# A change to a kernel

A Trainium2 kernel in raw Bass. Each change is traced through the code before it is run; then its result is given, and at the end why.

## The inputs

From the reference program:

~~~python
D_MODEL = 1024
BATCH = 1
SEQ = 1024
DEPTH = 1
DEC_BATCH = 8
DEC_SEQ = 1
PAST_LEN = 1024
PAGE_SIZE = 128
HEAD_DIM = 64
NSA_HEADS = 8
CMP_BLOCK = 32
SEL_BLOCK = 64
TOP_N = 16
WINDOW = 512
DIFF_HEADS = 4
DIFF_KV_HEADS = 2
DIFF_GROUP = DIFF_HEADS // DIFF_KV_HEADS
DIFF_VDIM = 2 * HEAD_DIM
NSA_WIDTH = NSA_HEADS * HEAD_DIM
DIFF_WIDTH = DIFF_HEADS * DIFF_VDIM
D_FF = ((8 * D_MODEL + 3 * 256 - 1) // (3 * 256)) * 256
Q_BLOCK = 128
CACHE_SIZES = (HEAD_DIM, HEAD_DIM, HEAD_DIM, HEAD_DIM, DIFF_KV_HEADS * 2 * HEAD_DIM, DIFF_KV_HEADS * DIFF_VDIM)
CACHE_W = sum(CACHE_SIZES)
WIN_W = 2 * HEAD_DIM
IN_SIZES = (NSA_WIDTH, CACHE_W, WIN_W, 3 * NSA_HEADS, DIFF_HEADS * 2 * HEAD_DIM, 2 * D_MODEL)
IN_W = sum(IN_SIZES)
FORCE_SCORE = 1e9
NEG_INF = -1e30
EPS = 1e-6
kernel_name = 'nsa_diffattn_gated_merge_step'
~~~

The reference program's inputs, by name, type and shape:

~~~text
x_prompt: float32 [1, 1024, 1024]
x_sample: float32 [8, 1, 1024]
cache_kv: float32 [1, 80, 128, 768]
state_win_kv: float32 [1, 8, 512, 128]
page_table: int32 [8, 8]
c_prompt: float32 [1, 1024]
c_sample: float32 [8, 1024]
w_ada: float32 [1, 1024, 6144]
b_ada: float32 [1, 6144]
norm1_g: float32 [1, 1024]
norm2_g: float32 [1, 1024]
w_in: float32 [1, 1024, 3992]
nsa_q_norm: float32 [1, 64]
nsa_k_norm: float32 [1, 3, 64]
nsa_cmp_wk: float32 [1, 32]
nsa_cmp_wv: float32 [1, 32]
nsa_cmp_pe: float32 [1, 32, 64]
diff_q_norm: float32 [1, 64]
diff_k_norm: float32 [1, 64]
diff_lambda: float32 [1, 4, 64]
diff_subln: float32 [1, 128]
w_br_nsa: float32 [1, 512, 1024]
w_br_diff: float32 [1, 512, 1024]
w_out: float32 [1, 1024, 1024]
w_ffn_in: float32 [1, 1024, 5632]
w_ffn_out: float32 [1, 2816, 1024]
~~~

## The kernel

This version passes the check below. Parts that the changes do not touch are left out, as marked.

~~~python
from contextlib import ExitStack
import numpy as np
import concourse.bass as bass
from concourse import mybir
F32 = mybir.dt.float32
F32R = mybir.dt.float32r
I32 = mybir.dt.int32
ALU = mybir.AluOpType
ACT = mybir.ActivationFunctionType
AX = mybir.AxisListType
ds = bass.ds
P = 128
D = 1024
KD = D // P
SEQ = 1024
TT = SEQ // P
NDEC = 8
NTOK = SEQ + NDEC
NC9 = NDEC + 1
HD = 64
NH = 8
NDH = 4
# ... lines 23 to 30 left out
C_QN, C_CK, C_CV, C_SK, C_SV, C_DK, C_DV, C_WK, C_WV, C_G, C_QD, C_M = np.cumsum(
# ... lines 32 to 55 left out
    def sb(self, name, shape, dt=F32, side=None):
        return self.stack.enter_context(self.nc.sbuf_tensor(f"{self.tag}_{name}", shape, dt, side=side or self.side))
    def ps(self, name, shape, dt=F32):
        return self.stack.enter_context(self.nc.psum_tensor(f"{self.tag}_{name}", shape, dt))
    def sem(self, name):
        self.sems.append(self.nc.alloc_semaphore(f"{self.tag}_{name}"))
        return self.sems[-1]
    def pool_sem(self, name):
        return self.nc.alloc_semaphore(f"{self.tag}_{name}")
def f32(ap):
    return ap.bitcast(F32)
def modulation_and_h(nc, io, g):
    ZC = 486
    NZ = ZW // ZC
    with Scope(nc, "mod") as s:
# ... lines 71 to 76 left out
        junk = s.sb("junk", [P, D])
# ... lines 78 to 87 left out
        c_in, w_in, x_in, xs_in = s.sem("c_in"), [s.sem(f"w_in{i}") for i in range(3)], [s.pool_sem(f"x_in{t}") for t in range(TT)], s.pool_sem("xs_in")
# ... lines 89 to 99 left out
        with nc.Block() as block:
# ... lines 101 to 124 left out
            def _(act):
# ... lines 126 to 137 left out
                for n in range(2 * KD):
# ... lines 139 to 143 left out
                    act.activation(hf[n % 2][:], pt[n % 3][:], ACT.Identity, bias=g.modT[:, k, NDEC:NC9],
                                   scale=aT[:, k, NDEC:NC9]).then_inc(h_sb, 1)
# ... lines 146 to 251 left out
    g.tsel = a.sb("tsel", [P, SEQ])
    g.twin = a.sb("twin", [P, WINDOW + P])
    g.tcmp = a.sb("tcmp", [P, TT * 32])
# ... lines 255 to 401 left out
    g.oss = s.sb("oss", [P, TT, NDH])
    g.G = s.sb("G", [P, TT, 24])
    g.rows_out = s.sem("rows_out")
def prepare_keys(nc, io, g, a):
    g.kkd = a.sb("kkd", [P, 4 * SEQ], F32R)
# ... lines 407 to 410 left out
    with Scope(nc, "keys") as s:
# ... lines 412 to 423 left out
        with nc.Block() as block:
# ... lines 425 to 451 left out
            def low(dve, i):
                dve.wait_ge(khi, i + 1)
                dve.tensor_tensor(g.kk[i][HD:P, :], pk[i % 2][HD:P, :], f32(g.kk[i][HD:P, :]), ALU.subtract).then_inc(klo, 1)
            @block.vector
            def _(dve):
# ... lines 457 to 465 left out
                for i, (c, slot, gain) in enumerate(KEYS):
                    if i >= 1:
                        dve.wait_ge(kd, i)
                    dve.tensor_tensor(knorm[:], g.z[:, 0:TT, c:c + HD],
                                      rs[:, 0:TT, slot:slot + 1].broadcast_to([P, TT, HD]), ALU.mult).then_inc(kn, 1)
# ... lines 471 to 480 left out
                dve.reciprocal(kcs[:], kcs[:]).then_inc(cs, 1)
# ... lines 482 to 489 left out
                dve.tensor_tensor(g.kkc[HD:P, :], pkc[HD:P, :], f32(g.kkc[HD:P, :]), ALU.subtract).then_inc(cs, 1)
def key_chunks(n):
    return [(c, min(n, c + 512)) for c in range(0, n, 512)]
def nsa_attention(nc, io, g):
    TILES = [7, 0, 6, 1, 5, 2, 4, 3]
    NU = 2 * TT
    head_units = [(k, i, 0, 0, (i + 1) * P) if b == 0 else (k, i, 1, max(0, i - 4) * P, (i + 1) * P)
                  for k, i in enumerate(TILES) for b in range(2)]
    units = [(h, *x) for h in range(NH) for x in head_units]
    UT = len(units)
    LAG = 3
    Q_AT, T_AT, V_AT = 10, 4, 5
    items = []
    for u, x in enumerate(units):
        h, at = x[0], u % NU
        if u == 0:
            items.append(("queries", 0))
        if at == 0:
            items.append(("compressed", h))
        if at == T_AT:
            items.append(("turned", h))
        if at == V_AT:
            items.append(("blocks", h))
# ... lines 513 to 520 stand in the diff
    VCOL = (C_SV, C_WV)
    with Scope(nc, "nsa") as s:
        qd = s.sb("qd", [P, TT, 2, HD])
        qhi = [s.sb(f"qhi{i}", [P, SEQ], F32R) for i in range(2)]
        qlo = [s.sb(f"qlo{i}", [P, SEQ], F32R) for i in range(2)]
        prob = [s.sb(f"prob{i}", [P, SEQ]) for i in range(4)]
        probT = [s.sb(f"probT{i}", [P, TT, P]) for i in range(2)]
        nmax = s.sb("nmax", [P, NU])
        total = s.sb("total", [P, NU])
        share = s.sb("share", [P, 2, 2])
        scmp = s.sb("scmp", [P, TT, 32])
        cm = s.sb("cm", [P, TT])
        cs = s.sb("cs", [P, TT])
        pcT = s.sb("pcT", [P, 2, P])
        sc = [s.ps(f"sc{i}", [P, SEQ]) for i in range(2)]
# ... lines 536 to 542 stand in the diff
        c_step, c_exp, c_ev, c_add = (s.sem(n) for n in ("c_step", "c_exp", "c_ev", "c_add"))
        NC = 8
        with nc.Block() as block:
            @block.sync
            def _(sp):
                sp.wait_ge(g.rows_out, 32)
            @block.gpsimd
            def _(pool):
                for h in range(NH):
                    if h:
                        pool.wait_ge(q_ps, h)
                    for d in range(2):
                        pool.tensor_copy(qd[:, :, d, :], g.z[:, 0:TT, C_QN + h * HD:C_QN + (h + 1) * HD]).then_inc(q_dup, 1)
            @block.tensor
            def _(pe):
# ... lines 558 to 563 left out
                def transpose_probs(v):
                    nt = (units[v][5] - units[v][4]) // P
                    pe.wait_ge(p_full, v + 1)
                    for gr in range(groups[v]):
                        if gr == 0:
                            if v:
                                pe.wait_ge(tp_act, v)
                        elif second[v]:
                            pe.wait_ge(tp_dve, second[v])
                        for q in range(4 * gr, min(nt, 4 * gr + 4)):
                            mm = pe.transpose(tp[gr][:, (q - 4 * gr) * P:(q - 4 * gr + 1) * P],
                                              prob[v % 4][:, q * P:(q + 1) * P], g.ident[:])
                        mm.then_inc(tp_full, 1)
                def values(v):
                    h, k, i, b, k0, k1 = units[v]
                    nt = (k1 - k0) // P
                    if b == 0 and v >= 4:
                        pe.wait_ge(o_free, v // 2 - 1)
                    pe.wait_ge(tp_act, v + 1)
                    for gr in range(groups[v]):
                        if gr:
                            pe.wait_ge(tp_dve, second[v] + 1)
                        for q in range(4 * gr, min(nt, 4 * gr + 4)):
# ... lines 587 to 603 stand in the diff
                    if kind == "turned":
                        pe.wait_ge(c_step, x * NC + NC)
                        for half in range(2):
                            mm = pe.transpose(sc[slot][:, half * P:(half + 1) * P],
                                              scmp[:, 4 * half:4 * half + 4, :].rearrange("p t n -> p (t n)"), g.ident[:])
                        mm.then_inc(sc_full, 1)
                    if kind == "blocks":
                        pe.wait_ge(c_ev, x + 1)
                        for half in range(2):
                            mm = pe.matmul(sc[slot][:, half * 4 * HD:(half + 1) * 4 * HD], pcT[:, half, :],
                                           g.vcb[:].rearrange("p a b -> p (a b)"), start=True, stop=True)
                        mm.then_inc(sc_full, 1)
                    if kind == "unit":
                        h, k, i, b, k0, k1 = units[x]
                        score(slot, 0, h, i, k0, k1, g.kk[b]).then_inc(sc_full, 1)
                        if x >= LAG:
                            transpose_probs(x - LAG)
                        if x >= LAG + 1:
                            values(x - LAG - 1)
                for x in range(UT, UT + LAG + 1):
                    if x < UT + LAG:
                        transpose_probs(x - LAG)
                    values(x - LAG - 1)
            @block.scalar
            def _(act):
                def evacuate(v):
                    nt = (units[v][5] - units[v][4]) // P
                    n = min(4, nt)
                    act.wait_ge(tp_full, turned_up_to[v] + 1)
                    if v >= 2:
                        act.wait_ge(pv_done, v - 1)
                    act.activation(probT[v % 2][:, 0:n, :].rearrange("p a b -> p (a b)"), tp[0][:, 0:n * P],
                                   ACT.Copy).then_inc(tp_act, 1)
# ... lines 637 to 643 stand in the diff
                            evacuate(x - LAG)
                        act.wait_ge(biased, x + 1)
                        act.activation(prob[x % 4][:, 0:k1 - k0], prob[x % 4][:, 0:k1 - k0], ACT.Exp, bias=nmax[:, x % NU:x % NU + 1],
                                       scale=-1.0, accum_out=total[:, x % NU:x % NU + 1]).then_inc(p_full, 1)
                        if x % NU == 0:
                            act.wait_ge(c_step, h * NC + 2)
                            act.activation(scmp[:], scmp[:], ACT.Exp).then_inc(c_exp, 1)
                for v in range(UT - LAG, UT):
                    evacuate(v)
            @block.vector
            def _(dve):
                def finish(v):
                    h, k, i, b, k0, k1 = units[v]
                    f, at = v // 2, v % NU - 1
                    dve.wait_ge(pv_done, v + 1)
                    r = share[:, f % 2, :]
                    dve.reciprocal(r, total[:, at:at + 2]).then_inc(shares, 1)
                    dve.wait_ge(shares, 2 * f + 1)
                    dve.tensor_tensor(r, r, g.G[:, i, h * 3 + 1:h * 3 + 3], ALU.mult).then_inc(shares, 1)
                    dve.wait_ge(shares, 2 * f + 2)
                    o = g.z[:, i, C_QN + h * HD:C_QN + (h + 1) * HD]
                    dve.wait_ge(c_add, h + 1)
                    dve.scalar_tensor_tensor(out=o, in0=out[f % 2][:, 0, 0:HD], scalar=share[:, f % 2, 0:1], in1=o,
                                             op0=ALU.mult, op1=ALU.add).then_inc(o_step, 1)
                    dve.wait_ge(o_step, f + 1)
                    dve.scalar_tensor_tensor(out=o, in0=out[f % 2][:, 1, 0:HD], scalar=share[:, f % 2, 1:2], in1=o,
                                             op0=ALU.mult, op1=ALU.add).then_inc(o_free, 1)
                def compressed(h, at):
# ... lines 672 to 675 left out
                    if at == 0:
                        step(dve.tensor_reduce(cm[:], scmp[:], AX.X, ALU.max), 1)
                        dve.tensor_tensor(scmp[:], scmp[:], all32(cm), ALU.subtract).then_inc(c_step, 1)
                    if at == 1:
                        dve.wait_ge(c_exp, h + 1)
                        step(dve.tensor_tensor(scmp[:], scmp[:], g.seen[:].rearrange("p (t n) -> p t n", t=TT), ALU.mult), 3)
                        step(dve.tensor_reduce(cs[:], scmp[:], AX.X, ALU.add), 4)
                    if at == 2:
                        step(dve.tensor_scalar(cm[:], cs[:], 1e-30, None, ALU.max), 5)
                        step(dve.reciprocal(cs[:], cm[:]), 6)
                        step(dve.tensor_tensor(cs[:], cs[:], g.G[:, 0:TT, h * 3:h * 3 + 1].rearrange("p t a -> p (t a)"), ALU.mult), 7)
                        dve.tensor_tensor(scmp[:], scmp[:], all32(cs), ALU.mult).then_inc(c_step, 1)
                def second_half(v):
                    nt = (units[v][5] - units[v][4]) // P
                    dve.wait_ge(tp_full, turned_up_to[v] + 2)
                    if v >= 2:
                        dve.wait_ge(pv_done, v - 1)
                    dve.tensor_copy(probT[v % 2][:, 4:nt, :].rearrange("p a b -> p (a b)"),
                                    tp[1][:, 0:(nt - 4) * P]).then_inc(tp_dve, 1)
                def halve_slopes(t):
                    dve.tensor_scalar(t[:], t[:], 0.5, None, ALU.mult).then_inc(tab, 1)
# ... lines 697 to 723 stand in the diff
                        table = g.tsel if b == 0 else g.twin
                        dve.wait_ge(sc_full, scored[n])
                        if x >= 4:
# ... lines 727 to 734 stand in the diff
                        v = x - LAG - 2
                        if v >= 0 and units[v][3] == 1:
                            finish(v)
                for x in range(UT, UT + LAG + 2):
                    if x < UT + LAG and groups[x - LAG] == 2:
                        second_half(x - LAG)
                    v = x - LAG - 2
                    if units[v][3] == 1:
# ... lines 743 to 757 stand in the diff
        total = s.sb("total", [P, NU])
        share = s.sb("share", [P, TT, 2])
        factor = s.sb("factor", [P, 2])
        oss = g.oss
        junk = [s.sb(f"junk{i}", [P, P]) for i in range(2)]
# ... lines 763 to 774 stand in the diff
            o = g.z[:, :, C_QD + j * 2 * HD:C_QD + (j + 1) * 2 * HD]
            eng.wait_ge(o_inv, 1 if j < NDH - 1 else 2)
            eng.tensor_tensor(o, o, oss[:, :, j:j + 1].broadcast_to([P, TT, 2 * HD]), ALU.mult).then_inc(o_norm, 1)
            eng.wait_ge(o_norm, 2 * j + 1)
            eng.tensor_tensor(o, o, g.subln[:].unsqueeze(1).broadcast_to([P, TT, 2 * HD]), ALU.mult).then_inc(o_norm, 1)
        with nc.Block() as block:
# ... lines 781 to 955 stand in the diff
                normalise_head(dve, NDH - 1)
T_CMP, T_SN, T_S, T_FIRST, T_MAP, T_IDX, T_SUM, T_END = np.cumsum(
    [0, 32, 4, 2, 2, 2, 15, 16]).tolist()
def decode_table():
    r = np.arange(16)
    t = np.zeros((16, T_END), np.float32)
    slope_a = 2.0 ** -(r % 8 + 1.0)
    t[:, T_CMP:T_SN] = slope_a[:, None] * (32 * np.arange(32) + 31 - PAST)
    t[:, T_SN:T_S] = r[:, None] // 4 == np.arange(4)
    t[:, T_S:T_FIRST] = r[:, None] // 8 == np.arange(2)
    t[:, T_FIRST:T_MAP] = r[:, None] == 8 * np.arange(2)
    t[:, T_MAP:T_IDX] = r[:, None] % 4 // 2 == np.arange(2)
    t[:, T_IDX:T_SUM] = np.arange(1, 16)
    t[:, T_SUM:T_END] = r[:, None] // 8 == r[None, :] // 8
    return t
def merge_branches(nc, io, g):
    KB = NH * HD // P
    with Scope(nc, "br") as s:
# ... lines 974 to 983 left out
        NU = 4 * KB + 1
# ... lines 985 to 997 left out
        with nc.Block() as block:
            @block.sync
            def _(sp):
                with sp.Fori(0, KD // 2) as i:
                    for j in range(2):
                        n = i * 2 + j
                        sp.wait_ge(raw_free, n + 1)
                        sp.dma_start(raw[j][:, 0:KB, :], w_a[:, :, ds(n * P, P)]).then_inc(w_in[j], 16)
                        sp.dma_start(raw[j][:, KB:2 * KB, :], w_b[:, :, ds(n * P, P)]).then_inc(w_in[j], 16)
                        sp.wait_ge(gate_free, n + 1)
                        sp.dma_start(gate[j], gate_v[ds(n * P, P), :, :]).then_inc(gate_in[j], 16)
# ... lines 1009 to 1011 left out
            def _(act):
                for u in range(NU):
                    act.wait_ge(oT_ps, u + 1)
                    act.activation(oT(u)[1], oT(u)[0], ACT.Copy).then_inc(oT_hi_done, 1)
# ... lines 1016 to 1089 left out
def output_and_norm(nc, io, g):
    NU = TT + 1
    with Scope(nc, "out") as s:
# ... lines 1093 to 1099 left out
        junk = raw[0][:, 0:4, :].rearrange("p a b -> p (a b)")
# ... lines 1101 to 1122 left out
        with nc.Block() as block:
# ... lines 1124 to 1142 left out
            def _(act):
# ... lines 1144 to 1147 left out
                for t in order:
# ... lines 1149 to 1160 left out
                    elif t != "decode":
                        for k in range(KD):
# ... lines 1163 to 1167 left out
                            act.activation(hf[u % 2][:], pt[u % 3][:], ACT.Identity, bias=g.modT[:, 3 * KD + k, NDEC:NC9],
                                           scale=aT[:, k, NDEC:NC9]).then_inc(h_sb, 1)
# ... lines 1170 to 1263 left out
def feed_forward(nc, io, g):
    NF = D_FF // P
    NU = TT + 1
    NO = 3 * KD
    with Scope(nc, "ffn") as s:
# ... lines 1269 to 1279 left out
        total = g.x2[:].rearrange("p t d -> p (t d)")[:, 0:KD * NTOK].rearrange("p (k t) -> p k t", k=KD)
# ... lines 1281 to 1299 left out
        with nc.Block() as block:
# ... lines 1301 to 1440 left out
            def finish(dve):
                f = NF - 1
                dve.wait_ge(o_read, f * NO + NO + 4)
                late = total[:, :, SEQ:NTOK]
                dve.tensor_tensor(late, late, g.modT[:, 5 * KD:6 * KD, 0:NDEC], ALU.mult).then_inc(scaled_s, 1)
                bank = (pg, pv)
                for t in range(NU):
                    r = rows(t)
                    dve.wait_ge(xr_in[t], 16)
                    if t >= 2:
                        dve.wait_ge(y_out[t % 2], t // 2 * 16)
                    for c in range(2):
                        cs = slice(c * 512, (c + 1) * 512)
                        dve.wait_ge(y_ps, 2 * t + c + 1)
                        dve.tensor_tensor(y[t % 2][0:r, cs], bank[c][t % 2][0:r, :], xr[t % 4][0:r, cs], ALU.add).then_inc(y_ready, 1)
# ... lines 1456 to 1489 left out
def gates_and_decode(nc, io, g):
    NM = MC // P
    NP = NDEC // 2
    R = 16
# ... lines 1494 to 1498 left out
    S_SEL, S_DIF, S_WIN, S_END = 0, NK * R, 2 * NK * R, 2 * NK * R + (NW + 1) * R
    KW = 512
    with Scope(nc, "dec") as s:
# ... lines 1502 to 1516 left out
        bias = s.sb("bias", [P, S_END])
        pos = s.sb("pos", [P, 2, NK])
        posi = s.sb("posi", [P, NK], I32)
        tab = s.sb("tab", [R, T_END])
# ... lines 1521 to 1564 left out
        sc = s.ps("sc", [P, 512])
# ... lines 1566 to 1576 left out
        dsq_done, dsq_free, q_ready, k_ready, q_ps, kn_ps, q_done, gat = (
# ... lines 1578 to 1591 left out
        with nc.Block() as block:
# ... lines 1593 to 1784 left out
            def _(pe):
# ... lines 1786 to 1846 left out
                def score(p, y):
# ... lines 1848 to 1850 left out
                    for q in range(4):
                        t = 4 * c + q
                        key = kT[at % 3][:, q * P:(q + 1) * P]
# ... lines 1854 to 1870 left out
                def values(p, part):
                    new = lambda at: sco[0:1, at:at + R]
                    if part == 0:
                        pe.wait_ge(exps, p + 1)
                        pe.wait_ge(vnew_in, 48 * (p + 1))
                        pe.wait_ge(sv_done, p + 1)
                        for t in range(NPAGE):
                            pe.matmul(oa[0:R, 0:P], sco[:, S_SEL + t * R:S_SEL + (t + 1) * R], svc[:, :, t, :], start=(t == 0), stop=False)
                        mm = pe.matmul(oa[0:R, 0:P], new(S_SEL + NPAGE * R), vnew[:, 0:P], start=False, stop=True)
                        mm.then_inc(pv, 1)
                    elif part == 1:
                        pe.wait_ge(wv_in[p % 2], p // 2 * 32 + 32)
                        for t in range(NW):
                            pe.matmul(oa[0:R, P:2 * P], sco[:, S_WIN + t * R:S_WIN + (t + 1) * R], wval[p % 2][:, t].rearrange("p x c -> p (x c)"), start=(t == 0), stop=False)
                        pe.matmul(oa[0:R, P:2 * P], new(S_WIN + NW * R), vnew[:, P:2 * P], start=False, stop=True)
                        pe.matmul(oa[0:R, 2 * P:3 * P], pCT[:], vc[:].rearrange("p a b -> p (a b)"), start=True, stop=True)
                        pe.wait_ge(sums, p + 1)
                        for i in range(3):
                            pe.matmul(oa[0:R, 384 + i:385 + i], ps[:, i, :], ones[:, 0:1], start=True, stop=True)
                    else:
                        if part == 2:
                            pe.wait_ge(v_in, 256 * (p + 1))
                        for t in range(4 * (part - 2), 4 * (part - 1)):
                            pe.matmul(odf[0:R, :], sco[:, S_DIF + t * R:S_DIF + (t + 1) * R], vin[:, :, t, :], start=(t == 0), stop=False)
                        if part == 3:
                            pe.matmul(odf[0:R, :], new(S_DIF + NPAGE * R), vnew[:, 256:768], start=False, stop=True).then_inc(pv, 1)
# ... lines 1897 to 1944 left out
            def _(dve):
# ... lines 1946 to 2034 left out
                def compressed(p):
# ... lines 2036 to 2218 left out
        g.ident = s.sb("ident", [P, P])
# ... lines 2220 to 2237 left out
        g.neglam = c.sb("neglam", [P, 1])
# ... lines 2239 to 2294 left out
    for name, shape in _OUTS:
        io[name] = nc.dram_tensor(f"out_{name}", shape, F32, kind="ExternalOutput").ap()
    for name, shape in _SCRATCH:
# ... lines 2298 to 2301 left out
~~~

## The check

Each version is built for the chip and then run in the instruction-level simulator with its race detector on. The run must end, and the outputs must be finite and agree with the reference within bounds. A version can fail by a data race, a semaphore race, a deadlock, NaN or inf, wrong values, a read of memory that it has not written, or a refusal by the build. The simulator fills memory that was never written with NaN and refuses most reads of bytes that still belong to an earlier tile. The race detector takes semaphore waits and drains, with what follows from them, as order. Queue order serves between TensorE's matmuls and transposes, except in the row-tile case below; on another engine it does not order a compute instruction's write after an earlier compute instruction's read, whatever the distance. It also counts as data races, when nothing orders them, two engines on one PSUM bank and 32-partition quadrant, reads included; two matmuls from different row tiles of one tiling mode into one bank and quadrant; and two Pool instructions in which different Q7 cores both read or both write the same 16 partitions, the cores being counted from each operand's start partition. A wait on an engine's compute instruction covers its earlier compute instructions. Most reads of SBUF or PSUM bytes last written under another tensor's name are refused, padding included.

## Change 1, to the kernel above

~~~diff
--- before.py
+++ after.py
@@ -513,8 +513,8 @@
         if at == Q_AT and h + 1 < NH:
             items.append(("queries", h + 1))
         items.append(("unit", u))
-    place = {x: n for n, x in enumerate(items)}
     scored = np.cumsum([kind != "queries" for kind, x in items]).tolist()
+    HALF = SEQ // 2
     groups = [(x[5] - x[4] + 511) // 512 for x in units]
     turned_up_to = np.cumsum([0] + groups).tolist()
     second = np.cumsum([0] + [n - 1 for n in groups]).tolist()
@@ -536,7 +536,7 @@
         tp = [s.ps(f"tp{i}", [P, 512]) for i in range(2)]
         out = [s.ps(f"out{i}", [P, 2, P]) for i in range(2)]
         q_dup, q_ps, q_hi = s.sem("q_dup"), s.sem("q_ps"), s.sem("q_hi")
-        sc_full, sc_free = s.sem("sc_full"), s.sem("sc_free")
+        sc_full, q_lo, c_in = s.sem("sc_full"), s.sem("q_lo"), s.sem("c_in")
         tab, biased, p_full = s.sem("tab"), s.sem("biased"), s.sem("p_full")
         tp_full, tp_act, tp_dve = s.sem("tp_full"), s.sem("tp_act"), s.sem("tp_dve")
         pv_done, o_free, shares, o_step = s.sem("pv_done"), s.sem("o_free"), s.sem("shares"), s.sem("o_step")
@@ -587,17 +587,28 @@
                             mm = pe.matmul(out[v // 2 % 2][:, b, :], probT[v % 2][:, q, :],
                                            g.z[:, k0 // P + q, VCOL[b]:VCOL[b] + P], start=(q == 0), stop=(q == nt - 1))
                     mm.then_inc(pv_done, 1)
+                def drained(kind, x):
+                    if kind == "queries":
+                        pe.wait_ge(q_lo, 2 * x + 2)
+                    if kind == "compressed":
+                        pe.wait_ge(c_in, x + 1)
+                    if kind == "turned":
+                        pe.wait_ge(c_ev, x + 1)
+                    if kind == "blocks":
+                        pe.wait_ge(c_add, x + 1)
+                    if kind == "unit":
+                        pe.wait_ge(biased, x + 1)
                 for n, (kind, x) in enumerate(items):
                     slot = n % 2
                     if n >= 2:
-                        pe.wait_ge(sc_free, n - 1)
+                        drained(*items[n - 2])
                     if kind == "queries":
                         pe.wait_ge(q_dup, 2 * x + 2)
                         for t in range(TT):
                             mm = pe.transpose(sc[slot][:, t * P:(t + 1) * P], qd[:, t].rearrange("p a b -> p (a b)"), g.ident[:])
                         mm.then_inc(q_ps, 1)
                     if kind == "compressed":
-                        pe.wait_ge(sc_free, place["queries", x] + 1)
+                        pe.wait_ge(q_lo, 2 * x + 2)
                         for i in range(TT):
                             mm = score(slot, 32 * i, x, i, 0, 32, g.kkc)
                         mm.then_inc(sc_full, 1)
@@ -637,7 +648,8 @@
                 for n, (kind, x) in enumerate(items):
                     if kind == "queries":
                         act.wait_ge(q_ps, x + 1)
-                        act.activation(qhi[x % 2][:], sc[n % 2][:], ACT.Copy).then_inc(q_hi, 1)
+                        for a in range(0, SEQ, HALF):
+                            act.activation(qhi[x % 2][:, a:a + HALF], sc[n % 2][:, a:a + HALF], ACT.Copy).then_inc(q_hi, 1)
                     if kind == "unit":
                         h, k, i, b, k0, k1 = units[x]
                         if x >= LAG:
@@ -697,27 +709,27 @@
                 for n, (kind, x) in enumerate(items):
                     at_sc = sc[n % 2]
                     if kind == "queries":
-                        dve.wait_ge(q_hi, x + 1)
-                        dve.tensor_tensor(qlo[x % 2][:], at_sc[:], f32(qhi[x % 2][:]), ALU.subtract).then_inc(sc_free, 1)
+                        for y, a in enumerate(range(0, SEQ, HALF)):
+                            dve.wait_ge(q_hi, 2 * x + y + 1)
+                            dve.tensor_tensor(qlo[x % 2][:, a:a + HALF], at_sc[:, a:a + HALF], f32(qhi[x % 2][:, a:a + HALF]),
+                                              ALU.subtract).then_inc(q_lo, 1)
                     if kind == "compressed":
+                        if x:
+                            dve.wait_ge(biased, x * NU)
                         for t in (g.tcmp, g.tsel, g.twin):
                             halve_slopes(t)
                         dve.wait_ge(tab, x * 3 + 3)
                         dve.wait_ge(sc_full, scored[n])
                         tn = lambda a: a.rearrange("p (t n) -> p t n", t=TT)
-                        dve.tensor_tensor(scmp[:], tn(at_sc[:, 0:TT * 32]), tn(g.tcmp[:]), ALU.add).then_inc(sc_free, 1)
-                        dve.wait_ge(sc_free, n + 1)
+                        dve.tensor_tensor(scmp[:], tn(at_sc[:, 0:TT * 32]), tn(g.tcmp[:]), ALU.add).then_inc(c_in, 1)
+                        dve.wait_ge(c_in, x + 1)
                     if kind == "turned":
                         dve.wait_ge(sc_full, scored[n])
                         dve.tensor_copy(pcT[:].rearrange("p a b -> p (a b)"), at_sc[:, 0:2 * P]).then_inc(c_ev, 1)
-                        dve.wait_ge(c_ev, x + 1)
-                        dve.sem_inc(sc_free, 1)
                     if kind == "blocks":
                         dve.wait_ge(sc_full, scored[n])
                         dve.tensor_copy(g.z[:, 0:TT, C_QN + x * HD:C_QN + (x + 1) * HD],
                                         at_sc[:, 0:TT * HD].rearrange("p (t d) -> p t d", d=HD)).then_inc(c_add, 1)
-                        dve.wait_ge(c_add, x + 1)
-                        dve.sem_inc(sc_free, 1)
                     if kind == "unit":
                         h, k, i, b, k0, k1 = units[x]
                         w = SEQ if b == 0 else WINDOW + P
@@ -727,8 +739,6 @@
                             dve.wait_ge(tp_full, turned_up_to[x - 3])
                         dve.tensor_tensor_reduce(prob[x % 4][:, 0:k1 - k0], at_sc[:, 0:k1 - k0], table[:, w - (k1 - k0):w], -1.0, 3e38,
                                                  ALU.add, ALU.min, nmax[:, x % NU:x % NU + 1]).then_inc(biased, 1)
-                        dve.wait_ge(biased, x + 1)
-                        dve.sem_inc(sc_free, 1)
                         compressed(h, x % NU)
                         if x >= LAG and groups[x - LAG] == 2:
                             second_half(x - LAG)
@@ -743,15 +753,24 @@
                         finish(v)
                 halve_slopes(g.tsel)
 def diff_attention(nc, io, g):
+    TILES = [7, 0, 6, 1, 5, 2, 4, 3]
     NU = 2 * TT
-    groups = [(i + 4) // 4 for i in range(TT)]
+    pairs = [(j, k, i) for j in range(NDH) for k, i in enumerate(TILES)]
+    NPAIR = len(pairs)
+    Q_AT = 4
+    HALF = SEQ // 2
+    items = [("queries", m) for m in range(2)]
+    for p, (j, k, i) in enumerate(pairs):
+        if k == Q_AT and j + 1 < NDH:
+            items += [("queries", 2 * (j + 1) + m) for m in range(2)]
+        items += [("scores", 2 * p + m) for m in range(2)]
+    groups = [(i + 4) // 4 for j, k, i in pairs]
+    turned_up_to = np.cumsum([0] + groups).tolist()
     second = np.cumsum([0] + [n - 1 for n in groups]).tolist()
-    NG2 = second[TT]
-    NT = TT + NG2
     with Scope(nc, "dif") as s:
         qd = s.sb("qd", [P, TT, 2, 2, HD])
-        qhi = [s.sb(f"qhi{m}", [P, SEQ], F32R) for m in range(2)]
-        qlo = [s.sb(f"qlo{m}", [P, SEQ], F32R) for m in range(2)]
+        qhi = [s.sb(f"qhi{m}", [P, SEQ], F32R) for m in range(4)]
+        qlo = [s.sb(f"qlo{m}", [P, SEQ], F32R) for m in range(4)]
         prob = [s.sb(f"prob{i}", [P, SEQ]) for i in range(6)]
         probT = [s.sb(f"probT{i}", [P, TT, P]) for i in range(2)]
         nmax = s.sb("nmax", [P, NU])
@@ -763,12 +782,11 @@
         sc = [s.ps(f"sc{i}", [P, SEQ]) for i in range(2)]
         tp = [s.ps(f"tp{i}", [P, 512]) for i in range(2)]
         out = [s.ps(f"out{i}", [P, P]) for i in range(2)]
-        q_dup, q_ps, q_hi, q_lo = s.sem("q_dup"), s.sem("q_ps"), s.sem("q_hi"), s.sem("q_lo")
-        sc_full, sc_free = s.sem("sc_full"), s.sem("sc_free")
+        q_dup, q_ps, q_hi = s.sem("q_dup"), s.sem("q_ps"), s.sem("q_hi")
+        sc_full, q_lo = s.sem("sc_full"), s.sem("q_lo")
         tab, biased, p_full = s.sem("tab"), s.sem("biased"), s.sem("p_full")
         joined, shares = s.sem("joined"), s.sem("shares")
         tp_full, tp_act, tp_dve = s.sem("tp_full"), s.sem("tp_act"), s.sem("tp_dve")
-        turn = s.sem("turn")
         pv_done, o_free, o_step = s.sem("pv_done"), s.sem("o_free"), s.sem("o_step")
         o_mean, o_root, o_inv, o_norm = s.sem("o_mean"), s.sem("o_root"), s.sem("o_inv"), s.sem("o_norm")
         def normalise_head(eng, j):
@@ -781,175 +799,182 @@
             @block.gpsimd
             def _(pool):
                 for j in range(NDH):
-                    pool.wait_ge(q_ps, j * 2 + 1)
+                    if j:
+                        pool.wait_ge(q_ps, 2 * j)
                     for m in range(2):
                         for d in range(2):
                             c = C_QD + (2 * j + m) * HD
                             pool.tensor_copy(qd[:, :, m, d, :], g.z[:, 0:TT, c:c + HD]).then_inc(q_dup, 1)
-                pool.wait_ge(q_ps, NDH * 2 + 1)
-                pool.sem_inc(q_dup, 4)
                 for j in range(NDH - 1):
                     normalise_head(pool, j)
             @block.tensor
             def _(pe):
-                pe.sem_inc(pv_done, 2)
-                pe.sem_inc(q_ps, 1)
-                def transpose_queries(j):
-                    pe.wait_ge(q_dup, j * 4 + 4)
-                    for m in range(2):
-                        pe.wait_ge(sc_free, j * (NU + 2) + m + 1)
-                        for t in range(TT):
-                            mm = pe.transpose(sc[m][:, t * P:(t + 1) * P], qd[:, t, m].rearrange("p a b -> p (a b)"), g.ident[:])
-                        mm.then_inc(q_ps, 1)
-                def transpose_probs(j, v):
-                    nt = v + 1
-                    pe.wait_ge(joined, j * TT + v + 1)
+                def transpose_probs(v):
+                    i = pairs[v][2]
+                    pe.wait_ge(joined, v + 1)
                     for gr in range(groups[v]):
                         if gr == 0:
-                            pe.wait_ge(tp_act, j * TT + v + 1)
-                        else:
-                            pe.wait_ge(tp_dve, j * NG2 + second[v] + 1)
-                        for q in range(4 * gr, min(nt, 4 * gr + 4)):
+                            if v:
+                                pe.wait_ge(tp_act, v)
+                        elif second[v]:
+                            pe.wait_ge(tp_dve, second[v])
+                        for q in range(4 * gr, min(i + 1, 4 * gr + 4)):
                             mm = pe.transpose(tp[gr][:, (q - 4 * gr) * P:(q - 4 * gr + 1) * P],
                                               prob[2 * (v % 3)][:, q * P:(q + 1) * P], g.ident[:])
                         mm.then_inc(tp_full, 1)
-                def values(n, j, v):
-                    nt = v + 1
-                    pe.wait_ge(o_free, j * TT + v + 1)
+                def values(v):
+                    j, k, i = pairs[v]
+                    if v >= 2:
+                        pe.wait_ge(o_free, v - 1)
+                    pe.wait_ge(tp_act, v + 1)
+                    at = C_DV + j // 2 * 2 * HD
                     for gr in range(groups[v]):
-                        if gr == 0:
-                            pe.wait_ge(tp_act, j * TT + v + 2)
-                        else:
-                            pe.wait_ge(tp_dve, j * NG2 + second[v] + 2)
-                        for q in range(4 * gr, min(nt, 4 * gr + 4)):
-                            mm = pe.matmul(out[v % 2][:], probT[v % 2][:, q, :],
-                                           g.z[:, q, ds(n * 2 * HD + C_DV, 2 * HD)], start=(q == 0), stop=(q == nt - 1))
+                        if gr:
+                            pe.wait_ge(tp_dve, second[v] + 1)
+                        for q in range(4 * gr, min(i + 1, 4 * gr + 4)):
+                            mm = pe.matmul(out[v % 2][:], probT[v % 2][:, q, :], g.z[:, q, at:at + 2 * HD], start=(q == 0), stop=(q == i))
                     mm.then_inc(pv_done, 1)
-                def scores(n, j, i):
-                    for m in range(2):
-                        pe.wait_ge(sc_free, j * (NU + 2) + 2 * i + m + 3)
-                        for a, b in key_chunks((i + 1) * P):
-                            for x, q in enumerate((qhi[m], qlo[m])):
-                                mm = pe.matmul(sc[m][:, a:b], q[:, i * P:(i + 1) * P], g.kkd[:, ds(n * 2 * SEQ + m * SEQ + a, b - a)],
-                                               start=(x == 0), stop=(x == 1))
-                        mm.then_inc(sc_full, 1)
-                transpose_queries(0)
-                with pe.Fori(0, NDH // 2) as n:
-                    for gg in range(2):
-                        j = n * 2 + gg
-                        for i in range(TT + 3):
-                            if i < TT:
-                                scores(n, j, i)
-                            if i == TT:
-                                transpose_queries(j + 1)
-                            if 2 <= i < TT + 2:
-                                transpose_probs(j, i - 2)
-                            if i > 2:
-                                values(n, j, i - 3)
+                def drained(kind, x):
+                    if kind == "queries":
+                        pe.wait_ge(q_lo, 2 * x + 2)
+                    if kind == "scores":
+                        pe.wait_ge(biased, x + 1)
+                for n, (kind, x) in enumerate(items):
+                    slot, m = n % 2, x % 2
+                    if n >= 2:
+                        drained(*items[n - 2])
+                    if kind == "queries":
+                        pe.wait_ge(q_dup, 2 * x + 2)
+                        for t in range(TT):
+                            mm = pe.transpose(sc[slot][:, t * P:(t + 1) * P], qd[:, t, m].rearrange("p a b -> p (a b)"), g.ident[:])
+                        mm.then_inc(q_ps, 1)
+                        continue
+                    p = x // 2
+                    j, k, i = pairs[p]
+                    if k == 0:
+                        pe.wait_ge(q_lo, 4 * j + 2 * m + 2)
+                    at = j % 2 * 2 + m
+                    for a, b in key_chunks((i + 1) * P):
+                        key = (j // 2 * 2 + m) * SEQ
+                        for y, q in enumerate((qhi[at], qlo[at])):
+                            mm = pe.matmul(sc[slot][:, a:b], q[:, i * P:(i + 1) * P], g.kkd[:, key + a:key + b], start=(y == 0), stop=(y == 1))
+                    mm.then_inc(sc_full, 1)
+                    if m == 1:
+                        if p >= 2:
+                            transpose_probs(p - 2)
+                        if p >= 3:
+                            values(p - 3)
+                transpose_probs(NPAIR - 2)
+                values(NPAIR - 3)
+                transpose_probs(NPAIR - 1)
+                values(NPAIR - 2)
+                values(NPAIR - 1)
             @block.scalar
             def _(act):
-                act.sem_inc(tp_act, 1)
-                act.sem_inc(o_free, 2)
-                def finish(j, i):
-                    act.wait_ge(pv_done, j * TT + i + 3)
-                    act.activation(g.z[:, i, ds(j * 2 * HD + C_QD, 2 * HD)], out[i % 2][:], ACT.Copy, scale=share[:, i, 0:1]).then_inc(o_step, 1)
-                    act.activation(junk[i % 2][:], out[i % 2][:], ACT.Square, scale=share[:, i, 0:1],
-                                   accum_out=oss[:, i, ds(j, 1)]).then_inc(o_free, 1)
-                def queries_hi(j):
-                    for m in range(2):
-                        act.wait_ge(q_ps, j * 2 + m + 2)
-                        act.activation(qhi[m][:], sc[m][:], ACT.Copy).then_inc(q_hi, 1)
-                queries_hi(0)
-                for j in range(NDH):
-                    for i in range(TT + 2):
-                        if i > 1:
-                            v = i - 2
-                            n = min(4, v + 1)
-                            act.wait_ge(tp_full, j * NT + v + second[v] + 1)
-                            act.wait_ge(pv_done, j * TT + v + 1)
-                            act.activation(probT[v % 2][:, 0:n, :].rearrange("p a b -> p (a b)"), tp[0][:, 0:n * P],
-                                           ACT.Copy).then_inc(tp_act, 1)
-                        if i < TT:
-                            for m in range(2):
-                                u = 2 * i + m
-                                act.wait_ge(biased, j * NU + u + 1)
-                                pr = prob[u % 6][:, 0:(i + 1) * P]
-                                act.activation(pr, pr, ACT.Exp, bias=nmax[:, u:u + 1], scale=-1.0,
-                                               accum_out=total[:, u:u + 1]).then_inc(p_full, 1)
-                        if i == TT:
-                            queries_hi(j + 1)
-                        if i >= 4:
-                            finish(j, i - 4)
-                        if i == 5 and j == NDH - 1:
-                            act.wait_ge(o_mean, 1)
-                            act.activation(oss[:, :, 0:j], oss[:, :, 0:j], ACT.Sqrt).then_inc(o_root, 1)
-                    finish(j, TT - 2)
-                    finish(j, TT - 1)
+                def evacuate(v):
+                    n = min(4, pairs[v][2] + 1)
+                    act.wait_ge(tp_full, turned_up_to[v] + 1)
+                    if v >= 2:
+                        act.wait_ge(pv_done, v - 1)
+                    act.activation(probT[v % 2][:, 0:n, :].rearrange("p a b -> p (a b)"), tp[0][:, 0:n * P],
+                                   ACT.Copy).then_inc(tp_act, 1)
+                def finish(v):
+                    j, k, i = pairs[v]
+                    act.wait_ge(pv_done, v + 1)
+                    act.activation(g.z[:, i, j * 2 * HD + C_QD:(j + 1) * 2 * HD + C_QD], out[v % 2][:], ACT.Copy, scale=share[:, i, 0:1]).then_inc(o_step, 1)
+                    act.activation(junk[v % 2][:], out[v % 2][:], ACT.Square, scale=share[:, i, 0:1],
+                                   accum_out=oss[:, i, j:j + 1]).then_inc(o_free, 1)
+                for n, (kind, x) in enumerate(items):
+                    if kind == "queries":
+                        act.wait_ge(q_ps, x + 1)
+                        for a in range(0, SEQ, HALF):
+                            act.activation(qhi[x % 4][:, a:a + HALF], sc[n % 2][:, a:a + HALF], ACT.Copy).then_inc(q_hi, 1)
+                        continue
+                    p, m = x // 2, x % 2
+                    j, k, i = pairs[p]
+                    if m == 0 and p >= 2:
+                        evacuate(p - 2)
+                    act.wait_ge(biased, x + 1)
+                    pr = prob[x % 6][:, 0:(i + 1) * P]
+                    act.activation(pr, pr, ACT.Exp, bias=nmax[:, x % NU:x % NU + 1], scale=-1.0,
+                                   accum_out=total[:, x % NU:x % NU + 1]).then_inc(p_full, 1)
+                    if m == 1 and p >= 4:
+                        finish(p - 4)
+                    if m == 1 and j == NDH - 1 and k == 6:
+                        act.wait_ge(o_mean, 1)
+                        act.activation(oss[:, :, 0:j], oss[:, :, 0:j], ACT.Sqrt).then_inc(o_root, 1)
+                evacuate(NPAIR - 2)
+                finish(NPAIR - 4)
+                evacuate(NPAIR - 1)
+                for v in range(NPAIR - 3, NPAIR):
+                    finish(v)
                 act.wait_ge(o_mean, 2)
                 act.activation(oss[:, :, NDH - 1:NDH], oss[:, :, NDH - 1:NDH], ACT.Sqrt).then_inc(o_root, 1)
             @block.vector
             def _(dve):
-                dve.sem_inc(sc_free, 2)
-                dve.sem_inc(tp_dve, 1)
                 dve.tensor_scalar(g.tsel[:], g.tsel[:], 512.0, None, ALU.mult).then_inc(tab, 1)
                 dve.wait_ge(tab, 1)
-                def quarter_slopes():
-                    dve.tensor_scalar(g.tsel[:], g.tsel[:], 0.25, None, ALU.mult).then_inc(tab, 1)
-                def queries_lo(j):
-                    for m in range(2):
-                        dve.wait_ge(q_hi, j * 2 + m + 1)
-                        dve.tensor_tensor(qlo[m][:], sc[m][:], f32(qhi[m][:]), ALU.subtract).then_inc(q_lo, 1)
-                        dve.wait_ge(q_lo, j * 2 + m + 1)
-                        dve.sem_inc(sc_free, 1)
+                def join(v):
+                    j, k, i = pairs[v]
+                    at = 2 * v % NU
+                    dve.wait_ge(p_full, 2 * v + 2)
+                    if v >= TT:
+                        dve.wait_ge(o_free, v - TT + 1)
+                    dve.reciprocal(share[:, i, :], total[:, at:at + 2]).then_inc(shares, 1)
+                    dve.wait_ge(shares, 2 * v + 1)
+                    dve.tensor_scalar(factor[:, v % 2:v % 2 + 1], share[:, i, 1:2], total[:, at:at + 1], g.neglam[:, 0:1],
+                                      ALU.mult, ALU.mult).then_inc(shares, 1)
+                    dve.wait_ge(shares, 2 * v + 2)
+                    p0, p1 = (prob[2 * (v % 3) + m][:, 0:(i + 1) * P] for m in range(2))
+                    dve.scalar_tensor_tensor(out=p0, in0=p1, scalar=factor[:, v % 2:v % 2 + 1], in1=p0,
+                                             op0=ALU.mult, op1=ALU.add).then_inc(joined, 1)
+                def second_half(v):
+                    i = pairs[v][2]
+                    dve.wait_ge(tp_full, turned_up_to[v] + 2)
+                    if v >= 2:
+                        dve.wait_ge(pv_done, v - 1)
+                    dve.tensor_copy(probT[v % 2][:, 4:i + 1, :].rearrange("p a b -> p (a b)"),
+                                    tp[1][:, 0:(i - 3) * P]).then_inc(tp_dve, 1)
                 def mean_heads(j0, j1):
-                    dve.wait_ge(o_free, j1 * TT + 2)
+                    dve.wait_ge(o_free, j1 * TT)
                     dve.tensor_scalar(oss[:, :, j0:j1], oss[:, :, j0:j1], 1.0 / (2 * HD), EPS, ALU.mult, ALU.add).then_inc(o_mean, 1)
                 def invert_heads(j0, j1):
                     dve.wait_ge(o_root, 1 if j1 < NDH else 2)
                     dve.reciprocal(oss[:, :, j0:j1], oss[:, :, j0:j1]).then_inc(o_inv, 1)
-                quarter_slopes()
-                queries_lo(0)
-                for j in range(NDH):
-                    dve.wait_ge(tab, j + 2)
-                    for i in range(TT + 2):
-                        if i == 4 and j == NDH - 1:
-                            mean_heads(0, j)
-                        if i == 7 and j == NDH - 1:
-                            invert_heads(0, j)
-                        if i < TT:
-                            n = (i + 1) * P
-                            for m in range(2):
-                                u = 2 * i + m
-                                dve.wait_ge(sc_full, j * NU + u + 1)
-                                if i >= 3:
-                                    v = i - 3
-                                    dve.wait_ge(tp_full, j * NT + v + second[v] + groups[v])
-                                else:
-                                    dve.wait_ge(pv_done, j * TT + 2)
-                                dve.sem_inc(turn, 1)
-                                dve.tensor_tensor_reduce(prob[u % 6][:, 0:n], sc[m][:, 0:n], g.tsel[:, SEQ - n:SEQ], -1.0, 3e38,
-                                                         ALU.add, ALU.min, nmax[:, u:u + 1]).then_inc(biased, 1)
-                                dve.wait_ge(biased, j * NU + u + 1)
-                                dve.sem_inc(sc_free, 1)
-                        if 0 < i <= TT:
-                            v = i - 1
-                            dve.wait_ge(p_full, j * NU + 2 * v + 2)
-                            dve.reciprocal(share[:, v, :], total[:, 2 * v:2 * v + 2]).then_inc(shares, 1)
-                            dve.wait_ge(shares, j * 2 * TT + 2 * v + 1)
-                            dve.tensor_scalar(factor[:, v % 2:v % 2 + 1], share[:, v, 1:2], total[:, 2 * v:2 * v + 1], g.neglam[:, 0:1],
-                                              ALU.mult, ALU.mult).then_inc(shares, 1)
-                            dve.wait_ge(shares, j * 2 * TT + 2 * v + 2)
-                            p0, p1 = (prob[2 * (v % 3) + m][:, 0:(v + 1) * P] for m in range(2))
-                            dve.scalar_tensor_tensor(out=p0, in0=p1, scalar=factor[:, v % 2:v % 2 + 1], in1=p0,
-                                                     op0=ALU.mult, op1=ALU.add).then_inc(joined, 1)
-                        if i > 1 and groups[i - 2] == 2:
-                            v = i - 2
-                            dve.wait_ge(tp_full, j * NT + v + second[v] + 2)
-                            dve.wait_ge(pv_done, j * TT + v + 1)
-                            dve.tensor_copy(probT[v % 2][:, 4:v + 1, :].rearrange("p a b -> p (a b)"),
-                                            tp[1][:, 0:(v - 3) * P]).then_inc(tp_dve, 1)
-                    queries_lo(j + 1)
-                    quarter_slopes()
+                for n, (kind, x) in enumerate(items):
+                    at_sc = sc[n % 2]
+                    if kind == "queries":
+                        for y, a in enumerate(range(0, SEQ, HALF)):
+                            dve.wait_ge(q_hi, 2 * x + y + 1)
+                            dve.tensor_tensor(qlo[x % 4][:, a:a + HALF], at_sc[:, a:a + HALF], f32(qhi[x % 4][:, a:a + HALF]),
+                                              ALU.subtract).then_inc(q_lo, 1)
+                        continue
+                    p, m = x // 2, x % 2
+                    j, k, i = pairs[p]
+                    if k == 0 and m == 0:
+                        if j:
+                            dve.wait_ge(biased, j * NU)
+                        dve.tensor_scalar(g.tsel[:], g.tsel[:], 0.25, None, ALU.mult).then_inc(tab, 1)
+                        dve.wait_ge(tab, j + 2)
+                    dve.wait_ge(sc_full, x + 1)
+                    if p >= 3:
+                        dve.wait_ge(tp_full, turned_up_to[p - 2])
+                    dve.tensor_tensor_reduce(prob[x % 6][:, 0:(i + 1) * P], at_sc[:, 0:(i + 1) * P], g.tsel[:, SEQ - (i + 1) * P:SEQ], -1.0, 3e38,
+                                             ALU.add, ALU.min, nmax[:, x % NU:x % NU + 1]).then_inc(biased, 1)
+                    if m == 0:
+                        continue
+                    if j == NDH - 1 and k == 5:
+                        mean_heads(0, j)
+                    if j == NDH - 1 and k == 7:
+                        invert_heads(0, j)
+                    if p >= 1:
+                        join(p - 1)
+                    if p >= 2 and groups[p - 2] == 2:
+                        second_half(p - 2)
+                join(NPAIR - 1)
+                for v in range(NPAIR - 2, NPAIR):
+                    if groups[v] == 2:
+                        second_half(v)
                 mean_heads(NDH - 1, NDH)
                 invert_heads(NDH - 1, NDH)
                 dve.wait_ge(o_norm, 2 * (NDH - 1))
~~~

### Trace

1. Hunks in order.
- NSA head: `place` goes, `HALF` = 512 comes.
- NSA semaphores: `sc_free` goes, `q_lo` and `c_in` come.
- NSA PE: `drained()` replaces the slot wait; "compressed" waits on `q_lo`.
- NSA ACT: query copy into `qhi` in two halves.
- NSA DVE: halves into `qlo`; new wait on `biased` before `halve_slopes`; waits plus `sem_inc(sc_free)` removed after turned, blocks and unit.
- Diff setup: `TILES`, `pairs`, `items`, `groups` per pair; `qhi`/`qlo` grow from 2 to 4 each.
- Diff semaphores: `sc_free` and `turn` go, with all seeding increments.
- Diff PE, ACT and DVE streams are rewritten over items; in pool only the `q_ps` waits and the closing `sem_inc` change.

2. NSA slots. The items begin queries0, compressed0, unit0, unit1, unit2, unit3, turned0, unit4, blocks0, unit5. At n=2 PE waits `q_lo` >= 2; DVE makes two q_lo increments per query. At n=3 it waits `c_in` >= 1, at n=4 `biased` >= 1, at n=8 (blocks0) `c_ev` >= 1. Item 10 follows blocks0 in its slot and waits `c_add` >= 1. The last unit, 127, waits on unit 125 through `biased` >= 126. Each count comes from the last reader of that slot. For queries ACT reads too, and q_lo follows q_hi. No slot is overwritten early.

3. Do the halves collide in PSUM? `sc` is 4096 bytes per partition, and 512 fp32 fill one 2 KiB bank, as the Trainium skill's PSUM page states. `sc` is allocated first in the scope. DVE reads half 0 after `q_hi` >= 2x+1 while ACT reads half 1 in the next bank; DVE reads half 1 after 2x+2. Different banks throughout.

4. What did the removed `biased` waits on DVE cover? In-place scaling of `g.tsel` and `g.twin` follows reads by earlier units. For head 1 the new `dve.wait_ge(biased, 16)` covers units 0..15; for head 7 it is 112. `g.tcmp` was last read by the c_in instruction, which DVE waited for. The final `halve_slopes(g.tsel)` follows finish(127), whose pv_done >= 128 implies p_full and so biased 128. Covered.

5. Other DVE reuse in NSA. `share[:, f % 2]` is rewritten at f after reads at f-2: pv_done >= 2f+2 includes values(2f), which waited `o_free` >= f-1, exactly finish f-2. `scmp` and `cs` of the next head follow turned's sc_full, behind PE's `c_step` wait. `pcT` is rewritten after blocks' sc_full. `finish` still waits `c_add` before touching `o`. `nmax` and `prob` are rewritten after transposes of x-4, which follow the Exp of x-4. `total` is rewritten by ACT at x after biased x+1, and finish of the old value lies earlier on DVE. All ordered.

6. NSA liveness. PE unit x needs only item n-2 drained; DVE unit x needs transposes of x-4, which PE issues behind unit x-1. The ACT query copy needs q_ps only. No cycle appears.

7. Diff query items. q_dup gives four increments per head; x=2j+m waits 4j+2m+2. Pool for head 1 waits q_ps >= 2, so both reads of old `qd` are over. For head 3 it waits 6. Insertions come in twos, so slot is always m. At p=4 the items queries 2 and 3 write `qhi[2]`, `qhi[3]`; head 1 reads `at` = 2+m, the same. Queries 4 reuse qhi[0]: q_ps 5 covers PE's earlier scores of head 0, and q_lo writes come after q_hi. Head starts wait q_lo >= 4j+2m+2, all halves.

8. Diff score and probability reuse. DVE at p>=3 waits `turned_up_to[p-2]`, which ends with transposes of pair p-3. For p=3: tiles 7,0,6 have groups 2,1,2; turned_up_to[1]=2, both groups of pair 0. Those transposes waited `joined` >= 1, which covers DVE's read of the odd prob buffer and the Exp. `nmax` (16 back) follows too.

9. Does `join` rewrite anything live? `share[:, i, :]` was read by ACT's finish(v-8), because the tile order repeats; v=8 waits o_free >= 1, v=31 waits 24, both exact. `factor[v % 2]` was read by join(v-2): p_full >= 2v+2 implies biased 2v+2, issued at p=v, behind join(v-2) at p=v-1. `total` of v-8 was read long before biased for pair v. That suspicion fails.

10. Diff PSUM and transposes. `out[v % 2]` is written after o_free >= v-1, meaning finish(v-2). `tp[0]` waits tp_act >= v, `tp[1]` waits tp_dve >= second[v]. `probT` writers wait pv_done >= v-1, values(v-2). For pair 0 (i=7), ACT copies 4 blocks and DVE copies 4:8 from 512 columns. Pair 5 (i=2) has one group and three blocks. Shapes agree.

11. Could ACT stall, since it does evacuate(p-2) before Exp(p)? Transposes(p-2) need joined p-1, from DVE at pair p-1, needing p_full 2p-2, already posted. Scores(p,1) need biased 2p, plus q_lo at a head start or query insertion. At the query insertion p=4 ACT has ended pair 3, and DVE needs p_full 6 there, already posted. It proceeds.

12. Tail: PE does transposes 30, values 29, transposes 31, values 30, 31. ACT: evacuate 30, finish 28, evacuate 31, finish 29..31. values(30) needs o_free 29, finish(28), present before evacuate(31); evacuate(31) needs pv_done 30, values(29), issued earlier. DVE: join(31), second_half(30) (i=4, group 2); pair 31 has i=3, none. second_half(30) waits pv_done 29, values(28), done in the loop. It drains.

13. Normalisation. mean_heads(0,3) waits o_free >= 24, finish(23), on ACT at p=27; DVE calls it at p=29. ACT takes Sqrt at p=30, DVE inverts at p=31. ACT writes column 3 of `oss` meanwhile, other bytes. The last calls wait o_free 32, o_root 2. Pool's rewrite of z follows o_inv, which follows every copy and finish of heads 0..2.

14. Slopes in diff: x512, wait tab 1, then x0.25 at each head start, wait tab j+2, with biased >= 16j before. Head 0 uses 128 times the inherited slope, as before. Keys at `(j // 2 * 2 + m) * SEQ` and values at C_DV + j//2*128 equal the old offsets.

15. Space: four more 4 KiB tensors, +16 KiB per partition. Scope dif holds roughly 73 KiB, z about 61 KiB, kkd 16 KiB, with tables and kk on top about 170 KiB. Some outer allocations are left out, so the total cannot be closed; nothing printed reaches 208 KiB.

16. Forecast: no fault is found. The riskiest access is DVE's in-place scaling of the slope tables after reads whose own waits were removed, closed by `dve.wait_ge(biased, x * NU)` and its diff twin; the unclosed space total is the remaining doubt.

Verdict before the run: it passes the check (chance of passing: 85 in 100).

### Result

The version passed the check. It also gave the right result on a Trainium2 chip.

## Why change 1 passed

A near version failed with a data race:

~~~text
RaceCondition: Single-core race (core 0)
WRITE(at_twin) without proper synchronization with prior op READ(at_twin) which is DVE instruction #615, but this WRITE is only synchronized with DVE instructions through #613.
[cut]
~~~

From that version to this one:

~~~diff
--- before.py
+++ after.py
@@ -715,4 +715,6 @@
                                               ALU.subtract).then_inc(q_lo, 1)
                     if kind == "compressed":
+                        if x:
+                            dve.wait_ge(biased, x * NU)
                         for t in (g.tcmp, g.tsel, g.twin):
                             halve_slopes(t)
@@ -951,4 +953,6 @@
                     j, k, i = pairs[p]
                     if k == 0 and m == 0:
+                        if j:
+                            dve.wait_ge(biased, j * NU)
                         dve.tensor_scalar(g.tsel[:], g.tsel[:], 0.25, None, ALU.mult).then_inc(tab, 1)
                         dve.wait_ge(tab, j + 2)
~~~

The access nearest to failing is the in-place scaling of the slope tables on DVE. The passing kernel waited `dve.wait_ge(biased, x + 1)` after every unit, and the change removes that together with `sem_inc(sc_free, 1)`. The last unit of each head has `b == 1` and reads `g.twin`. The next head's "compressed" item then runs `halve_slopes` on that table. The remaining waits of unit 15 do not reach that unit's own read.

The rule is the check's: queue order on DVE does not order a write after an earlier read, whatever the distance. The near version lacked the added lines. Its message names WRITE(at_twin) against READ(at_twin) in #615, with synchronisation only through #613. The read is likely unit 15's and the write head 1's first scaling of `g.twin`; the message names no source line. `dve.wait_ge(biased, x * NU)` waits for 16 at head 1 and 112 at head 7, which covers every earlier unit.

The diff-attention wait, `dve.wait_ge(biased, j * NU)`, stands before the like scaling of `g.tsel`; there `join`, issued behind the head's last read of that table, already waits on `shares`, which covers the read. The printed message stops at `at_twin`, so diff attention without its wait was not reached. PE's slot waits on `sc_free` are replaced by `drained`, which waits on the last reader of each slot; the other `sc_free` waits in NSA became waits on `q_lo` and `c_in`.

The trace in hindsight. The forecast was right. Step 4 decided it: it asked what the removed `biased` waits had covered and closed the table rewrite with 16 at head 1 and 112 at head 7. Step 14 did the same for `g.tsel` in diff attention, and step 16 named this pair as the riskiest access. Step 15 rested partly on left-out lines: the sizes of z, kk and other outer allocations; those of `g.tsel`, `g.twin` and `g.tcmp` are printed. The pass settles its open doubt, since the build found space for the extra 16 KiB per partition. It also bears out the liveness claims of steps 6, 11 and 12, because the run ended.

To carry over. When per-iteration self-waits are removed because a slot semaphore is replaced, list every buffer that engine later rewrites in place, and check that a wait still covers the last read, as for `g.twin` at each new head.
